# A change to a kernel

A Trainium2 kernel in Tile for eight cores. Each change is traced through the code before it is run; then its result is given, and at the end why.

## The inputs

From the reference program:

~~~python
D_MODEL = 1024
BATCH = 1
SEQ = 512
DEPTH = 1
DEC_BATCH = 1
DEC_SEQ = 256
PAST_LEN = 128
HEAD_DIM = 64
N_HEADS_A = 8
N_HEADS_B = 4
N_HEADS_TOTAL = N_HEADS_A + N_HEADS_B
DILATED_BRANCHES = ((128, 1), (512, 4), (2048, 16))
A_WIDTH = N_HEADS_A * HEAD_DIM
B_QK_WIDTH = N_HEADS_B * 2 * HEAD_DIM
B_V_WIDTH = N_HEADS_B * 2 * HEAD_DIM
IN_WIDTH = 3 * A_WIDTH + 2 * B_QK_WIDTH + B_V_WIDTH
MIX_WIDTH = A_WIDTH + B_V_WIDTH
NUM_BUCKETS = 32
MAX_DISTANCE = 1024
Q_BLOCK = 128
N_KEYS = 128
N_EXPERTS = N_KEYS * N_KEYS
PEER_HEADS = 8
D_KEY = 256
D_KEY_HALF = D_KEY // 2
PEER_TOPK = 16
TOKEN_CHUNK = 128
NORM_EPS = 1e-6
NEG_INF = -1e30
ATTN_SCALE = HEAD_DIM ** -0.5
kernel_name = 'hymba_dilated_diff_peer_encoder'
_drawn_inputs = setup_float32
def setup_float32(seed: int = 0) -> dict:
    key = jax.random.key(0)
    ks = jax.random.split(key, 20)
    f32 = jnp.float32
    def gain(k, shape):
        return 1.0 + 0.01 * jax.random.normal(k, shape, f32)
    return {
        'x_prompt': jax.random.normal(ks[0], (BATCH, SEQ, D_MODEL), f32),
        'x_sample': jax.random.normal(ks[1], (DEC_BATCH, DEC_SEQ, D_MODEL), f32),
        'rel_bias': 0.1 * jax.random.normal(ks[2], (NUM_BUCKETS, N_HEADS_TOTAL), f32),
        'attn_norm_g': gain(ks[3], (DEPTH, D_MODEL)),
        'w_in': jax.random.normal(ks[4], (DEPTH, D_MODEL, IN_WIDTH), f32) * D_MODEL ** -0.5,
        'q_norm_a': gain(ks[5], (DEPTH, HEAD_DIM)),
        'k_norm_a': gain(ks[6], (DEPTH, HEAD_DIM)),
        'q_norm_b': gain(ks[7], (DEPTH, HEAD_DIM)),
        'k_norm_b': gain(ks[8], (DEPTH, HEAD_DIM)),
        'lambda_q1': 0.1 * jax.random.normal(ks[9], (DEPTH, HEAD_DIM), f32),
        'lambda_k1': 0.1 * jax.random.normal(ks[10], (DEPTH, HEAD_DIM), f32),
        'lambda_q2': 0.1 * jax.random.normal(ks[11], (DEPTH, HEAD_DIM), f32),
        'lambda_k2': 0.1 * jax.random.normal(ks[12], (DEPTH, HEAD_DIM), f32),
        'diff_norm_g': gain(ks[13], (DEPTH, 2 * HEAD_DIM)),
        'w_out': jax.random.normal(ks[14], (DEPTH, MIX_WIDTH, D_MODEL), f32) * MIX_WIDTH ** -0.5,
        'ffn_norm_g': gain(ks[15], (DEPTH, D_MODEL)),
        'peer_w_q': jax.random.normal(ks[16], (DEPTH, D_MODEL, PEER_HEADS * D_KEY), f32) * D_MODEL ** -0.5,
        'peer_sub_keys': jax.random.normal(ks[17], (DEPTH, 2, N_KEYS, D_KEY_HALF), f32) * D_KEY_HALF ** -0.5,
        'peer_u': jax.random.normal(ks[18], (DEPTH, N_EXPERTS, D_MODEL), f32) * D_MODEL ** -0.5,
        'peer_v': jax.random.normal(ks[19], (DEPTH, N_EXPERTS, D_MODEL), f32) * D_MODEL ** -0.5,
    }
def setup_float32(seed=0):
    import zlib
    import numpy as np
    out = dict(_drawn_inputs(seed))
    spreads = {}
    factors = {'attn_norm_g': 6.214,
     'q_norm_a': 8.0,
     'k_norm_a': 8.0,
     'q_norm_b': 8.0,
     'k_norm_b': 8.0,
     'lambda_q1': 7.3,
     'lambda_k1': 8.0,
     'diff_norm_g': 8.0,
     'ffn_norm_g': 8.0,
     'peer_w_q': 4.334,
     'peer_sub_keys': 4.288,
     'peer_u': 4.779,
     'peer_v': 4.278,
     'lambda_q2': 8.0,
     'lambda_k2': 8.0}
    for name, (base, spread) in spreads.items():
        noise = np.random.default_rng([zlib.crc32(name.encode()), seed]).standard_normal(out[name].shape)
        drawn = base * np.exp(spread * noise) if base else spread * noise
        out[name] = __import__('jax').numpy.asarray(drawn.astype(out[name].dtype))
    for name, factor in factors.items():
        out[name] = (out[name] * factor).astype(out[name].dtype)
    return out
def setup_inputs():
    return {k: jnp.asarray(v).astype(jnp.bfloat16) for k, v in setup_float32(0).items()}
~~~

## The kernel

This version passes the check below.

~~~python
import math
import numpy as np
import ml_dtypes
import concourse.bass as bass
from concourse import mybir
F32 = mybir.dt.float32
BF = mybir.dt.bfloat16
HF = mybir.dt.float16
I32 = mybir.dt.int32
ACT = mybir.ActivationFunctionType
ALU = mybir.AluOpType
AX = mybir.AxisListType
GROUPS = [list(range(8))]
NEG = -3.0e38
def input_shard_spec():
    return {}
def _bucket(d):
    n = np.abs(d)
    large = 8 + (
        np.log(np.maximum(n, 1).astype(np.float32) / np.float32(8))
        / np.float32(math.log(1024 / 8)) * np.float32(8)
    ).astype(np.int32)
    large = np.minimum(large, 15)
    return (d > 0).astype(np.int32) * 16 + np.where(n < 8, n, large)
def _consts():
    d = 512 - np.arange(1024)
    onehot = np.zeros((34, 1024), np.float32)
    onehot[_bucket(d), np.arange(1024)] = -1.0
    a = np.abs(d)
    cnt = (a <= 64) * 1.0 + ((d % 4 == 0) & (a <= 256)) + (d % 16 == 0)
    logc = np.where(cnt > 0, -np.log(np.maximum(cnt, 1)), 1e30).astype(np.float32)
    onehot[32] = logc.astype(ml_dtypes.bfloat16).astype(np.float32)
    onehot[33] = np.where(cnt > 0, logc - onehot[32], 0.0)
    ident = np.eye(128, dtype=np.float32)
    bf = ml_dtypes.bfloat16
    return onehot.astype(bf), ident.astype(bf)
ET = mybir.EngineType
def _bc(ap, shape):
    return ap.to_broadcast(list(shape))
def kernel(tc, ins, outs):
    nc = tc.nc
    V, S, G, T, Y = nc.vector, nc.scalar, nc.gpsimd, nc.tensor, nc.sync
    c_oh, c_id = _consts()
    d_oh = nc.inline_tensor(c_oh, name="c_oh")
    d_id = nc.inline_tensor(c_id, name="c_id")
    tv_d = nc.dram_tensor("tv_scratch", [2, 1024], F32)
    xs_d = nc.dram_tensor("xs_scratch", [16, 1024], HF)
    pid = nc.sync.partition_id()
    from contextlib import ExitStack
    es = ExitStack()
    P = es.enter_context(tc.tile_pool(name="pers", bufs=1))
    psm = es.enter_context(tc.psum_pool(name="psm", bufs=4))
    pst = es.enter_context(tc.psum_pool(name="pst", bufs=2))
    psa = es.enter_context(tc.psum_pool(name="psa", bufs=1))
    qs = ExitStack()
    W = qs.enter_context(tc.tile_pool(name="wqp", bufs=1, side="right"))
    w_q = W.tile([128, 8, 2048], BF, name="w_q")
    w_out = W.tile([128, 8, 1024], BF, name="w_out")
    ident = P.tile([128, 128], BF, name="ident")
    uT = P.tile([128, 16, 8, 128], BF, name="uT")
    XA = P.tile([128, 8, 768], HF, name="XA")
    ident16 = P.tile([128, 128], HF, name="ident16")
    early = ExitStack()
    E = early.enter_context(tc.tile_pool(name="early", bufs=1))
    E2 = early.enter_context(tc.tile_pool(name="early2", bufs=3))
    xs = ExitStack()
    EX = xs.enter_context(tc.tile_pool(name="xw", bufs=1, side="right"))
    EX2 = xs.enter_context(tc.tile_pool(name="xw2", bufs=2, side="right"))
    KT = (E.tile([128, 4, 4, 128], BF, name="KTp"), E.tile([128, 2, 4, 128], BF, name="KTs"))
    QT = (E.tile([128, 2, 4, 128], BF, name="QTp"), E.tile([128, 2, 2, 128], BF, name="QTs"))
    VV = E.tile([128, 6, 192], HF, name="VV")
    O = E.tile([128, 6, 192], F32, name="O")
    ALL = tc.manual_schedule(engines={ET.PE, ET.Activation, ET.DVE, ET.Pool, ET.SP})
    ALL.__enter__()
    uTf = uT[:].rearrange("p n k t -> p (n k t)")
    x_sb = uTf[:, 0:6144].rearrange("p (b c) -> p b c", b=6)
    w_raw = uTf[:, 6144:9728].rearrange("p (k c) -> p k c", k=8)
    junk = uTf[:, 10240:11264]
    x_own = uTf[0:96, 11264:12288]
    xT = XA[:].rearrange("p r m -> p (r m)").bitcast(BF).rearrange("p (b k t) -> p b k t", b=6, k=8)
    w_hi = EX.tile([128, 8, 256], BF, name="w_hi")
    w_lo = EX.tile([128, 8, 256], BF, name="w_lo")
    w_v = EX.tile([128, 8, 192], HF, name="w_v")
    tv = O[0:2].rearrange("p b c -> p (b c)")[:, 0:1024]
    oh = KT[1][0:34].rearrange("p a b t -> p (a b t)")[:, 0:1024]
    w3 = ins["w_in"][0].rearrange("(k p) c -> p k c", p=128)
    g8 = EX.tile([8, 128], BF, name="g8")
    rb = EX.tile([34, 2], BF, name="rb")
    g8b = EX.tile([8, 128], BF, name="g8b")
    gnb = EX.tile([128, 4, 64], BF, name="gnb")
    lam4 = EX.tile([96, 4, 64], BF, name="lam4")
    dgb = EX.tile([96, 128], BF, name="dgb")
    keys = EX.tile([128, 2, 128], BF, name="keys")
    def xload(blk):
        nme, r0 = ("x_prompt", blk * 128) if blk < 4 else ("x_sample", (blk - 4) * 128)
        Y.dma_start(out=x_sb[:, blk, :], in_=ins[nme][0, r0:r0 + 128, :])
    order = (0, 1, 2, 3, 4, 5)
    S.dma_start(out=ident[:], in_=d_id[:, :])
    S.dma_start(out=x_sb[:, order[0], :], in_=ins["x_prompt"][0, 0:128, :])
    S.dma_start(out=g8[:], in_=ins["attn_norm_g"][0].rearrange("(k p) -> k p", p=128))
    for (dst, base) in ((0, 0), (64, 512), (128, 1536), (192, 2048)):
        Y.dma_start(out=w_raw[:, :, dst:dst + 64], in_=w3[:, :, bass.ds(pid * 64 + base, 64)])
    xload(order[1])
    Y.dma_start(out=w_raw[:, :, 256:320], in_=w3[:, :, bass.ds(pid * 64 + 1024, 64)])
    Y.dma_start(out=w_raw[:, :, 320:448], in_=w3[:, :, bass.ds((pid // 2) * 128 + 2560, 128)])
    Y.dma_start(out=oh, in_=d_oh[:, :])
    Y.dma_start(out=rb[0:32, 0:1], in_=ins["rel_bias"][:, bass.ds(pid, 1)])
    Y.dma_start(out=rb[0:32, 1:2], in_=ins["rel_bias"][:, bass.ds((pid // 2) + 8, 1)])
    for i, nme in enumerate(("q_norm_a", "q_norm_b", "k_norm_a", "k_norm_b")):
        Y.dma_start(out=gnb[:, i, :], in_=ins[nme][0:1, :].partition_broadcast(128))
    for blk in order[2:]:
        xload(blk)
    Y.dma_start(out=g8b[:], in_=ins["ffn_norm_g"][0].rearrange("(k p) -> k p", p=128))
    Y.dma_start(out=x_own[0:64, :], in_=ins["x_prompt"][0, bass.ds(pid * 64, 64), :])
    Y.dma_start(out=x_own[64:96, :], in_=ins["x_sample"][0, bass.ds(pid * 32, 32), :])
    Y.dma_start(out=keys[:], in_=ins["peer_sub_keys"][0].rearrange("z n k -> n z k"))
    for i, nme in enumerate(("lambda_q1", "lambda_k1", "lambda_q2", "lambda_k2")):
        Y.dma_start(out=lam4[:, i, :], in_=ins[nme][0:1, :].partition_broadcast(96))
    Y.dma_start(out=dgb[:], in_=ins["diff_norm_g"][0:1, :].partition_broadcast(96))
    cneg = P.tile([128, 8], F32, name="cneg")
    G.memset(cneg[:], -0.5)
    G.memset(rb[32:34, 0:1], 1.0)
    G.memset(rb[32:34, 1:2], 0.0)
    iota_i = P.tile([128, 128], I32, name="iota_i")
    G.iota(iota_i[:], pattern=[[1, 128]], base=0, channel_multiplier=0)
    ones = P.tile([128, 128], F32, name="ones")
    G.memset(ones[:], 1.0)
    iota_f = EX.tile([128, 128], F32, name="iota_f")
    G.tensor_copy(out=iota_f[:], in_=iota_i[:])
    iota_r = P.tile([128, 128, 16], BF, name="iota_r")
    gT = E.tile([128, 16], F32, name="gT")
    def gtrans(src, c0):
        pg = pst.tile([128, 8], BF, name="tp")
        T.transpose(pg[:], src[:], ident[0:8, 0:8])
        V.tensor_copy(out=gT[:, c0:c0 + 8], in_=pg[:])
    def evac32(out, in_):
        V.tensor_scalar(out=out, in0=in_, scalar1=0, scalar2=None, op0=ALU.bitwise_or)
    ssx = E.tile([128, 6], F32, name="ssx")
    rsx = E.tile([128, 6], F32, name="rsx")
    epx = E.tile([128, 6], F32, name="epx")
    msx = E.tile([128, 6], F32, name="msx")
    xp = {}
    def xtrans(blk):
        pt = xp[blk] = pst.tile([128, 8, 128], BF, name="tp")
        for k in range(8):
            T.transpose(pt[:, k, :], x_sb[:, blk, k * 128:(k + 1) * 128], ident[:])
    def xevac(blk):
        evac32(xT[:, blk].rearrange("p k t -> p (k t)").bitcast(I32),
               xp[blk][:].rearrange("p k t -> p (k t)").bitcast(I32))
    def xstat(blk):
        S.activation(junk, x_sb[:, blk, :], ACT.Square, accum_out=ssx[:, blk:blk + 1])
        b = slice(blk, blk + 1)
        G.tensor_scalar(out=msx[:, b], in0=ssx[:, b], scalar1=1.0 / 1024, scalar2=1e-6, op0=ALU.mult, op1=ALU.add)
        G.tensor_scalar(out=epx[:, b], in0=msx[:, b], scalar1=1e-6, scalar2=None, op0=ALU.mult)
        G.tensor_tensor(out=rsx[:, b], in0=msx[:, b], in1=cneg[:, 0:1], op=ALU.pow)
    def rsqrt0(out, x):
        y = out.bitcast(I32)
        V.tensor_scalar(out=y, in0=x.bitcast(I32), scalar1=1, scalar2=None, op0=ALU.logical_shift_right)
        V.tensor_scalar(out=y, in0=y, scalar1=-1, scalar2=1597463007, op0=ALU.mult, op1=ALU.add)
    def newton(out, y0, x, shape):
        t = E2.tile(shape, F32, name="rs_t", bufs=1)
        for y in (y0, out):
            V.tensor_tensor(out=t[:], in0=y, in1=y, op=ALU.mult)
            V.scalar_tensor_tensor(out=t[:], in0=t[:], scalar=-0.5, in1=x, op0=ALU.mult, op1=ALU.mult)
            V.scalar_tensor_tensor(out=out, in0=t[:], scalar=1.5, in1=y, op0=ALU.add, op1=ALU.mult)
    gnf = EX.tile([128, 4, 64], F32, name="gnf")
    gg = EX.tile([128, 4, 64], F32, name="gg")
    pj, rqs, qks, tmps = {}, {}, {}, {}
    pv = {}
    def proj_qk(blk, k0=0, k1=8):
        if k0 == 0:
            pj[blk] = psm.tile([128, 256], F32, name="mm")
        for k in range(k0, k1):
            T.matmul(pj[blk][:], xT[:, blk, k, :], w_hi[:, k, :], start=(k == 0), stop=False)
            T.matmul(pj[blk][:], xT[:, blk, k, :], w_lo[:, k, :], start=False, stop=(k == 7))
    def proj_v(blk):
        pv[blk] = psm.tile([128, 192], F32, name="mm")
        for k in range(8):
            T.matmul(pv[blk][:], xT[:, blk, k, :], w_v[:, k, :], start=(k == 0), stop=(k == 7))
    def post_q1(blk):
        ps4 = pj[blk][:, 0:256].rearrange("p (g c) -> p g c", g=4)
        sq = EX2.tile([128, 4, 64], F32, name="sq")
        S.activation(sq[:], ps4, ACT.Square)
        ss = EX2.tile([128, 4], F32, name="ss")
        V.tensor_reduce(out=ss[:], in_=sq[:], axis=AX.X, op=ALU.add)
        s2 = EX2.tile([128, 4], F32, name="s2")
        G.tensor_scalar(out=s2[:], in0=ss[:], scalar1=1.0 / 64, scalar2=epx[:, blk:blk + 1], op0=ALU.mult, op1=ALU.add)
        rqs[blk] = EX2.tile([128, 4], F32, name="rq")
        G.tensor_tensor(out=rqs[blk][:], in0=s2[:], in1=cneg[:, 0:4], op=ALU.pow)
        tmps[blk] = EX2.tile([128, 4, 64], F32, name="qf")
        V.tensor_tensor(out=tmps[blk][:], in0=ps4, in1=gg[:], op=ALU.mult)
    def post_v(blk):
        S.activation(VV[:, blk, :], pv[blk][:], ACT.Copy, scale=rsx[:, blk:blk + 1])
    def post_q2(blk):
        qf = tmps[blk]
        V.tensor_tensor(out=qf[:], in0=qf[:], in1=_bc(rqs[blk][:].unsqueeze(2), [128, 4, 64]), op=ALU.mult)
        qf4 = qf[:].rearrange("p (a t) c -> p a t c", a=2)
        qk = qks[blk] = EX2.tile([128, 2, 6, 64], BF, name="qk")
        S.copy(out=qk[:, :, 0:4:2, :], in_=qf4)
        V.tensor_tensor(out=qk[:, :, 1:5:3, :], in0=qf4, in1=qk[:, :, 0:4:2, :], op=ALU.subtract)
        G.tensor_copy(out=qk[:, :, 3:6:2, :], in_=qk[:, :, 2:5:2, :])
    qp = {}
    def qktrans(blk):
        pt = qp[blk] = pst.tile([128, 6, 128], BF, name="tp")
        qkf = qks[blk][:].rearrange("p a s c -> p (a s c)")
        for s in range(6):
            T.transpose(pt[:, s, :], qkf[:, s * 128:(s + 1) * 128], ident[:])
    def qkevac(blk):
        pti = qp[blk][:].bitcast(I32)
        q, kb = (0, blk) if blk < 4 else (1, blk - 4)
        evac32(KT[q][:, kb].rearrange("p (a t) c -> p a t c", a=2).bitcast(I32),
               pti.rearrange("p (a t) c -> p a t c", a=2)[:, :, 1:3, :])
        ns, nb = (2, 4) if q == 0 else (4, 2)
        for a in range(2):
            evac32(QT[q][:, a].bitcast(I32).rearrange("p b (s j) -> p s b j", j=8)[:, ns * kb:ns * kb + ns],
                   pti[:, 3 * a, :].rearrange("p (s b j) -> p s b j", s=ns, b=nb))
    nlam = E.tile([96, 1], F32, name="nlam")
    dg = E.tile([96, 128], F32, name="dg")
    keysT = P.tile([128, 2, 128], BF, name="keysT")
    xoT = E.tile([128, 8, 96], BF, name="xoT")
    def consts1():
        lp = EX.tile([96, 2, 64], F32, name="lp")
        V.tensor_tensor(out=lp[:], in0=lam4[:, 0:4:2, :], in1=lam4[:, 1:4:2, :], op=ALU.mult)
        ls = EX.tile([96, 2], F32, name="ls")
        V.tensor_reduce(out=ls[:], in_=lp[:], axis=AX.X, op=ALU.add)
        le = EX.tile([96, 2], F32, name="le")
        S.activation(le[:], ls[:], ACT.Exp)
        V.scalar_tensor_tensor(out=nlam[:], in0=le[:, 1:2], scalar=-0.2, in1=le[:, 0:1], op0=ALU.add, op1=ALU.subtract)
        G.tensor_scalar(out=dg[:], in0=dgb[:], scalar1=0.8, scalar2=None, op0=ALU.mult)
    def consts2():
        gtrans(g8b, 8)
        pk = pst.tile([128, 2, 128], BF, name="tp")
        for z in range(2):
            T.transpose(pk[:, z, :], keys[:, z, :], ident[:])
        evac32(keysT[:].bitcast(I32), pk[:].bitcast(I32))
        po_ = pst.tile([128, 8, 96], BF, name="tp")
        for k in range(8):
            T.transpose(po_[:, k, :], x_own[:, k * 128:(k + 1) * 128], ident[0:96, 0:96])
        evac32(xoT[:].bitcast(I32), po_[:].bitcast(I32))
    tp_p = E.tile([128, 2, 560], F32, name="tp_p")
    tp_s = E.tile([128, 2, 272], F32, name="tp_s")
    NU = 6
    def toep(tile, a, n, o0, ln):
        v = tile[:, a, n - 1 - o0:n - o0]
        return bass.AP(v.tensor, v.offset, [list(v.ap[0]), [-1, ln]])
    units = [(0, u // 2, u % 2) for u in range(7)] + [(1, 0, 0), (0, 3, 1), (1, 0, 1), (1, 1, 0), (1, 1, 1)]
    SEQ = ((0, 512, 4, tp_p, 560), (512, 256, 2, tp_s, 272))
    st = {}
    def at_s(u):
        seq, b, a = units[u]
        t0, ln, nb, tpt, nT = SEQ[seq]
        qT = QT[seq][:, a, b, :]
        ps = psm.tile([128, 512], F32, name="mm")
        T.matmul(ps[:, 0:ln], qT, KT[seq][:, :, 2 * a, :], start=True, stop=False)
        T.matmul(ps[:, 0:ln], qT, KT[seq][:, :, 2 * a + 1, :], start=False, stop=True)
        sc = E2.tile([128, 512], F32, name="sc")
        mn = E2.tile([128, 1], F32, name="mn")
        o0 = (nb - 1 - b) * 16
        V.tensor_tensor_reduce(out=sc[:, 0:ln], in0=ps[:, 0:ln], in1=toep(tpt, a, nT, o0, ln), scale=1.0,
                               scalar=-NEG, op0=ALU.add, op1=ALU.min, accum_out=mn[:])
        pe = E2.tile([128, 512], HF, name="pe")
        z = E2.tile([128, 1], F32, name="z", bufs=4)
        S.activation(pe[:, 0:ln], sc[:, 0:ln], ACT.Exp, bias=mn[:], scale=-1.0, accum_out=z[:])
        st[u] = [pe, z]
    def at_t(u):
        seq, b, a = units[u]
        ln = SEQ[seq][1]
        pe, z = st[u]
        nk = ln // 128
        pt = pst.tile([128, 4, 128], HF, name="tp")
        for k in range(nk):
            T.transpose(pt[:, k, :], pe[:, k * 128:(k + 1) * 128], ident16[:])
        pT = E2.tile([128, 4, 128], HF, name="pT")
        evac32(pT[:, 0:nk, :].bitcast(I32), pt[:, 0:nk, :].bitcast(I32))
        rz = E2.tile([128, 1], F32, name="rz")
        V.reciprocal(out=rz[:], in_=z[:])
        st[u] = [pT, rz]
    def at_v(u):
        seq, b, a = units[u]
        t0, ln = SEQ[seq][0:2]
        nk = ln // 128
        pT, rz = st[u]
        w = 128 if a else 64
        c0 = 64 if a else 0
        po = psa.tile([128, 128], F32, name=f"y{u % 2}")
        for k in range(nk):
            T.matmul(po[:, 0:w], pT[:, k, :], VV[:, t0 // 128 + k, c0:c0 + w], start=(k == 0), stop=(k == nk - 1))
        S.activation(O[:, seq * 4 + b, c0:c0 + w], po[:, 0:w], ACT.Copy, scale=rz[:])
    un = {}
    def uload(n):
        un[n] = E2.tile([128, 1024], BF, name="un", bufs=NU)
        Y.dma_start(out=un[n][:], in_=ins["peer_u"][0, bass.ds(pid * 2048 + n * 128, 128), :])
    def utrans(n, on_dve, pool=None):
        pt = (pool or pst).tile([128, 8, 128], BF, name="mm" if pool else "tp")
        for k in range(8):
            T.transpose(pt[:, k, :], un[n][:, k * 128:(k + 1) * 128], ident[:])
        if on_dve:
            evac32(uT[:, n].rearrange("p k t -> p (k t)").bitcast(I32), pt[:].rearrange("p k t -> p (k t)").bitcast(I32))
        else:
            S.copy(out=uT[:, n], in_=pt[:])
        if n + NU < 16:
            uload(n + NU)
    def wprep(k):
        if k in (2, 5):
            G.tensor_scalar(out=w_hi[:, k, :], in0=w_raw[:, k, 0:256], scalar1=gT[:, k:k + 1], scalar2=None, op0=ALU.mult)
        else:
            S.activation(w_hi[:, k, :], w_raw[:, k, 0:256], ACT.Copy, scale=gT[:, k:k + 1])
        V.scalar_tensor_tensor(out=w_lo[:, k, :], in0=w_raw[:, k, 0:256], scalar=gT[:, k:k + 1],
                               in1=w_hi[:, k, :], op0=ALU.mult, op1=ALU.subtract)
    def vprep():
        for k in range(8):
            if k % 2:
                S.activation(w_v[:, k, :], w_raw[:, k, 256:448], ACT.Copy, scale=gT[:, k:k + 1])
            else:
                V.tensor_scalar(out=w_v[:, k, :], in0=w_raw[:, k, 256:448], scalar1=gT[:, k:k + 1], scalar2=None,
                                op0=ALU.mult)
    o = order
    zero = EX.tile([128, 256], BF, name="zero")
    V.memset(zero[:], 0.0)
    def warm_pe(n):
        pz = psm.tile([128, 256], F32, name="mm")
        for _ in range(n):
            T.matmul(pz[:], zero[:, 0:128], zero[:], start=True, stop=True)
    warm_pe(13)
    gtrans(g8, 0)
    G.tensor_copy(out=ident16[:], in_=ident[:])
    xtrans(o[0])
    xevac(o[0])
    warm_pe(13)
    xstat(o[0])
    G.memset(gg[:], 1.0)
    for k in range(4):
        wprep(k)
    proj_qk(o[0], 0, 4)
    xtrans(o[1])
    for k in range(4, 8):
        wprep(k)
    proj_qk(o[0], 4, 8)
    xevac(o[1])
    G.tensor_copy(out=gnf[:], in_=gnb[:])
    G.tensor_tensor(out=gg[:, 1:4:2, :], in0=gnf[:, 0:2, :], in1=gnf[:, 2:4, :], op=ALU.mult)
    G.tensor_scalar(out=gg[:, 1:4:2, :], in0=gg[:, 1:4:2, :], scalar1=-0.125, scalar2=None, op0=ALU.mult)
    vprep()
    post_q1(o[0])
    proj_qk(o[1])
    xstat(o[1])
    for h in range(2):
        pb = psa.tile([2, 512], F32, name=f"y{h}")
        T.matmul(pb[:], rb[:], oh[:, h * 512:(h + 1) * 512], start=True, stop=True)
        if h:
            V.tensor_copy(out=tv[:, 512:1024], in_=pb[:])
        else:
            S.copy(out=tv[:, 0:512], in_=pb[:])
    Y.dma_start(out=tv_d[:, :], in_=tv)
    for (tile, n, st_, x0) in ((tp_p, 560, 64, 1), (tp_s, 272, 32, 257)):
        for s_ in range(8):
            src = bass.AP(tv_d, x0 + st_ * s_, [[1, 16], [1024, 2], [1, n]])
            Y.dma_start(out=tile[16 * s_:16 * s_ + 16, :, :], in_=src)
    for n in range(NU):
        uload(n)
    for k in range(0, 8, 4):
        Y.dma_start(out=w_out[:, k:k + 4, :],
                    in_=ins["w_out"][0, k * 128:(k + 4) * 128, :].rearrange("(k p) c -> p k c", p=128))
    for k in range(8):
        Y.dma_start(out=w_q[:, k, :], in_=ins["peer_w_q"][0, k * 128:(k + 1) * 128, :])
    proj_v(o[0])
    post_q2(o[0])
    xtrans(o[2])
    post_v(o[0])
    xevac(o[2])
    post_q1(o[1])
    xstat(o[2])
    proj_v(o[1])
    qktrans(o[0])
    qkevac(o[0])
    def step(t):
        if t < 12:
            at_s(t)
        if 0 <= t - 2 < 12:
            at_t(t - 2)
        if 0 <= t - 3 < 12:
            at_v(t - 3)
    for i in range(2, 6):
        b, prev = o[i], o[i - 1]
        post_q2(prev)
        post_v(prev)
        proj_qk(b)
        if i < 5:
            xtrans(o[i + 1])
            xevac(o[i + 1])
        post_q1(b)
        if i < 5:
            xstat(o[i + 1])
        if i == 5:
            step(2)
        qktrans(prev)
        qkevac(prev)
        if i == 5:
            step(3)
            post_q2(b)
        proj_v(b)
        if i == 2:
            consts2()
        if i == 3:
            consts1()
        if i == 4:
            step(0)
            step(1)
        if i == 5:
            step(4)
    post_v(o[5])
    qktrans(o[5])
    step(5)
    qkevac(o[5])
    step(6)
    G.tensor_copy(out=iota_r[:], in_=_bc(iota_f[:].unsqueeze(2), [128, 128, 16]))
    xs.close()
    ms = ExitStack()
    EM = ms.enter_context(tc.tile_pool(name="mid", bufs=1, side="right", reuse_waits="tile"))
    for t in range(7, 12 + 3):
        step(t)
        if t == 11:
            utrans(0, False, psm)
        if t == 13:
            utrans(1, True, psm)
    OR = EM.tile([96, 8, 192], F32, name="OR")
    with tc.collective(replica_groups=GROUPS, shared_outs=[OR[0:64], OR[64:96]], sems=2) as cc:
        incs = [cc.remote_dma_broadcast_einops(OR[16 * b0:16 * b1], O[:, b0:b1, :], remote_sem=cc.sems[i],
                                               rearrange="R (S j) b c -> S (b j) R c", sizes={"S": 8, "j": 16})
                for i, (b0, b1) in enumerate(((0, 4), (4, 6)))]
        cc.wait_inc(cc.sems[0], incs[0], acquire=[OR[0:64]])
        cc.wait_inc(cc.sems[1], incs[1], acquire=[OR[64:96]])
    utrans(2, True)
    utrans(3, False)
    utrans(4, True, psm)
    ohi = [EM.tile([96, 512], HF, name=f"ohi{i}") for i in range(2)]
    ob = EM.tile([96, 4, 128], F32, name="ob")
    S.copy(out=ohi[0][:].rearrange("p (h c) -> p h c", h=8), in_=OR[:, :, 0:64])
    V.scalar_tensor_tensor(out=ob[:], in0=OR[:, 1:8:2, 64:192], scalar=nlam[:], in1=OR[:, 0:8:2, 64:192],
                           op0=ALU.mult, op1=ALU.add)
    oTs = [EM.tile([128, 4, 96], HF, name=f"oT{i}") for i in range(2)]
    def otrans(half):
        pt = psm.tile([128, 4, 96], HF, name="mm")
        for k in range(4):
            T.transpose(pt[:, k, :], ohi[half][:, k * 128:(k + 1) * 128], ident16[0:96, 0:96])
        evac32(oTs[half][:].bitcast(I32), pt[:].bitcast(I32))
    otrans(0)
    obj = E.tile([96, 128], F32, name="obj")
    obt = E.tile([96, 4], F32, name="obt")
    for h in range(4):
        V.tensor_tensor_reduce(out=obj[:], in0=ob[:, h, :], in1=ob[:, h, :], scale=1.0 / 128, scalar=1e-6,
                               op0=ALU.mult, op1=ALU.add, accum_out=obt[:, h:h + 1])
    utrans(5, False)
    obr = E.tile([96, 4], F32, name="obr")
    G.tensor_tensor(out=obr[:], in0=obt[:], in1=cneg[0:96, 0:4], op=ALU.pow)
    px = [psm.tile([128, 4, 96], F32, name="mm") for _ in range(2)]
    def x1mm(h, k0, k1):
        if k0 == 0:
            T.matmul(px[h][:], ident[:], xoT[:, 4 * h:4 * h + 4, :], start=True, stop=False)
        for d4 in range(4):
            d = 4 * h + d4
            for k in range(k0, k1):
                T.matmul(px[h][:, d4, :], w_out[:, k, d * 128:(d + 1) * 128], oTs[k // 4][:, k % 4, :], start=False,
                         stop=(k == 7 and d4 == 3))
    x1mm(0, 0, 4)
    x1mm(1, 0, 4)
    ohB = ohi[1][:].rearrange("p (h c) -> p h c", h=4)
    obd = EM.tile([96, 4, 128], F32, name="obd")
    V.tensor_tensor(out=obd[:], in0=ob[:], in1=_bc(dg[:].unsqueeze(1), [96, 4, 128]), op=ALU.mult)
    for h in range(4):
        if h % 2:
            S.activation(ohB[:, h, :], obd[:, h, :], ACT.Copy, scale=obr[:, h:h + 1])
        else:
            V.tensor_scalar(out=ohB[:, h, :], in0=obd[:, h, :], scalar1=obr[:, h:h + 1], scalar2=None, op0=ALU.mult)
    utrans(6, False)
    utrans(7, False)
    otrans(1)
    x1mm(0, 4, 8)
    x1mm(1, 4, 8)
    x1T = EM.tile([128, 8, 96], F32, name="x1T")
    x1g = EM.tile([128, 8, 96], F32, name="x1g")
    sqT = EM.tile([128, 8, 96], F32, name="sqT")
    sqs = EM.tile([128, 2, 96], F32, name="sqs")
    for h in range(2):
        S.activation(sqT[:, 4 * h:4 * h + 4, :], px[h][:], ACT.Square)
    for h in range(2):
        V.tensor_reduce(out=sqs[:, h, :], in_=sqT[:, 4 * h:4 * h + 4, :].rearrange("p k i -> p i k"), axis=AX.X,
                        op=ALU.add)
    for h in range(2):
        V.tensor_tensor(out=x1g[:, 4 * h:4 * h + 4, :], in0=px[h][:],
                        in1=_bc(gT[:, 8 + 4 * h:12 + 4 * h].unsqueeze(2), [128, 4, 96]), op=ALU.mult)
    for n in range(8, 12):
        utrans(n, False)
    for h in range(2):
        S.copy(out=x1T[:, 4 * h:4 * h + 4, :], in_=px[h][:])
    pn = psm.tile([128, 96], F32, name="mm")
    for h in range(2):
        T.matmul(pn[:], ones[:], sqs[:, h, :], start=(h == 0), stop=(h == 1))
    pn1 = psm.tile([96, 1], F32, name="mm")
    for h in range(2):
        T.matmul(pn1[:], sqs[:, h, :], ones[:, 0:1], start=(h == 0), stop=(h == 1))
    for n in range(12, 15):
        utrans(n, False)
    msT = EM.tile([128, 96], F32, name="msT")
    V.tensor_scalar(out=msT[:], in0=pn[:], scalar1=1.0 / 1024, scalar2=1e-6, op0=ALU.mult, op1=ALU.add)
    rs0 = EM.tile([128, 96], F32, name="rs0")
    rsqrt0(rs0[:], msT[:])
    XQ = [P.tile([128, 4, 96], HF, name=f"XQ{h}") for h in range(2)]
    for h in range(2):
        V.tensor_tensor(out=XQ[h][:], in0=x1g[:, 4 * h:4 * h + 4, :], in1=_bc(rs0[:].unsqueeze(1), [128, 4, 96]), op=ALU.mult)
    rsT = EM.tile([128, 96], F32, name="rsT")
    newton(rsT[:], rs0[:], msT[:], [128, 96])
    XN = P.tile([128, 8, 80], HF, name="XN")
    XAf = XA[:].rearrange("p r m -> p (r m)")
    XAh = [XAf[:, h * 2560:(h + 1) * 2560].rearrange("p (r m) -> p r m", r=8) for h in range(2)]
    with tc.collective(replica_groups=GROUPS, shared_outs=XAh, sems=2) as cc:
        for h in range(2):
            hs = slice(4 * h, 4 * h + 4)
            V.tensor_tensor(out=XN[:, hs], in0=x1g[:, hs, 0:80], in1=_bc(rsT[:, 0:80].unsqueeze(1), [128, 4, 80]),
                            op=ALU.mult)
            inc = cc.remote_dma_broadcast_einops(XAh[h], XN[:, hs].rearrange("p k i -> p (k i)"),
                                                 remote_sem=cc.sems[h], repeat="R p m -> S p R m")
        for h in range(2):
            cc.wait_inc(cc.sems[h], inc, acquire=[XAh[h]])
    XNs = EM.tile([128, 8, 16], HF, name="XNs")
    V.tensor_tensor(out=XNs[:], in0=x1g[:, :, 80:96], in1=_bc(rsT[:, 80:96].unsqueeze(1), [128, 8, 16]), op=ALU.mult)
    mst = EM.tile([96, 1], F32, name="mst")
    V.tensor_scalar(out=mst[:], in0=pn1[:], scalar1=1.0 / 1024, scalar2=1e-6, op0=ALU.mult, op1=ALU.add)
    rt0 = EM.tile([96, 1], F32, name="rt0")
    rsqrt0(rt0[:], mst[:])
    V.tensor_tensor(out=mst[:], in0=mst[:], in1=rt0[:], op=ALU.mult)
    V.tensor_tensor(out=mst[:], in0=mst[:], in1=rt0[:], op=ALU.mult)
    rst = P.tile([96, 1], F32, name="rst")
    G.tensor_tensor(out=rst[:], in0=mst[:], in1=cneg[0:96, 0:1], op=ALU.pow)
    X1P = P.tile([128, 2, 5, 16, 8], BF, name="X1P")
    x1v = x1T[:, :, 0:80].rearrange("p h (b j) -> p b j h", j=16)
    G.tensor_copy(out=X1P[:, 0], in_=x1v)
    G.tensor_tensor(out=X1P[:, 1], in0=x1v, in1=X1P[:, 0], op=ALU.subtract)
    x1s = P.tile([128, 8, 16], F32, name="x1s")
    G.tensor_copy(out=x1s[:], in_=x1T[:, :, 80:96])
    SP = EM.tile([96, 16, 128], F32, name="SP")
    M = P.tile([96, 8, 2, 16], F32, name="M")
    qg = {}
    def qmm(grp):
        pq = psm.tile([128, 4, 96], F32, name="mm")
        for i in range(4):
            pz = grp * 4 + i
            for k in range(8):
                T.matmul(pq[:, i, :], w_q[:, k, pz * 128:(pz + 1) * 128], XQ[k // 4][:, k % 4, :], start=(k == 0), stop=(k == 7))
        qg[grp] = EM.tile([128, 4, 96], HF, name=f"qh{grp % 2}")
        S.copy(out=qg[grp][:], in_=pq[:])
    def qscore(grp):
        pss = psm.tile([96, 4, 128], F32, name="mm")
        for i in range(4):
            T.matmul(pss[:, i, :], qg[grp][:, i, :], keysT[:, i % 2, :], start=True, stop=True)
        V.scalar_tensor_tensor(out=SP[:, grp * 4:grp * 4 + 4, :].bitcast(I32), in0=pss[:].bitcast(I32), scalar=-128,
                               in1=_bc(iota_i[0:96, :].unsqueeze(1), [96, 4, 128]),
                               op0=ALU.bitwise_and, op1=ALU.bitwise_or)
    def top16(rows, wks, fill):
        for (m, r), wk in zip(rows, wks):
            V.max(out=m[:, 0:8], in_=r)
        for (m, r), wk in zip(rows, wks):
            V.match_replace(out=wk[:], in_to_replace=m[:, 0:8], in_values=r, imm_value=fill)
        for (m, r), wk in zip(rows, wks):
            V.max(out=m[:, 8:16], in_=wk[:])
    wks = [EM.tile([96, 128], F32, name=f"wk{i}") for i in range(4)]
    def qtop(grp):
        top16([(M[:, pz // 2, pz % 2, :], SP[:, pz, :]) for pz in range(grp * 4, grp * 4 + 4)], wks, NEG)
    qmm(0)
    qmm(1)
    qscore(0)
    qmm(2)
    qtop(0)
    qscore(1)
    qmm(3)
    pxn = pst.tile([16, 8, 128], HF, name="tp")
    for k in range(8):
        T.transpose(pxn[:, k, :], XNs[:, k, :], ident16[:])
    qtop(1)
    qscore(2)
    utrans(15, False)
    warm = EM.tile([1, 8], F32, name="warm")
    S.activation(warm[:], cneg[0:1, :], ACT.Gelu)
    xr = EM.tile([16, 1024], HF, name="xr")
    S.copy(out=xr[:], in_=pxn[:].rearrange("t k d -> t (k d)"))
    Y.dma_start(out=xs_d[:, :], in_=xr[:])
    qtop(2)
    qscore(3)
    qtop(3)
    early.close()
    late = ExitStack()
    L = late.enter_context(tc.tile_pool(name="late", bufs=1, reuse_waits="tile"))
    L2 = late.enter_context(tc.tile_pool(name="late2", bufs=2, reuse_waits="tile"))
    ms.close()
    tk = ExitStack()
    TK = tk.enter_context(tc.tile_pool(name="topk", bufs=1, side="right", reuse_waits="tile"))
    NB, NX = 2, 3
    xb = {}
    def xbload(i):
        xb[i] = L2.tile([128, NB, 1024], HF, name="xb", bufs=NX)
        Y.dma_start(out=xb[i][:], in_=xs_d[i * NB:(i + 1) * NB, :].partition_broadcast(128))
    for i in range(NX):
        xbload(i)
    v_sb = L.tile([128, 16, 1024], BF, name="v_sb")
    def vload(n):
        G.tensor_copy(out=v_sb[0:1, n:n + 4, 0:1], in_=XA[0:1, 0, 0:4].unsqueeze(2))
        Y.dma_start(out=v_sb[:, n:n + 4, :],
                    in_=ins["peer_v"][0, bass.ds(pid * 2048 + n * 128, 512), :].rearrange("(n p) d -> p n d", p=128))
    for n in range(0, 16, 4):
        vload(n)
    A = L.tile([128, 16, 640], BF, name="A")
    XA5 = [a.rearrange("p r (k b j) -> p k b r j", k=4, b=5) for a in XAh]
    def ustage(n):
        for b0, nb in ((0, 3), (3, 2)):
            ps = psm.tile([128, 384], F32, name="mm")
            for k in range(8):
                T.matmul(ps[:, 0:nb * 128].rearrange("p (b r j) -> p b r j", b=nb, r=8), uT[:, n, k, :],
                         XA5[k // 4][:, k % 4, b0:b0 + nb], start=(k == 0), stop=(k == 7))
            S.activation(A[:, n, b0 * 128:(b0 + nb) * 128], ps[:, 0:nb * 128], ACT.Gelu)
    for n in range(4):
        ustage(n)
    IDX = TK.tile([96, 8, 2, 16], I32, name="IDX")
    V.tensor_scalar(out=IDX[:], in0=M[:].bitcast(I32), scalar1=127, scalar2=None, op0=ALU.bitwise_and)
    MS = TK.tile([96, 8, 2, 16], F32, name="MS")
    V.tensor_scalar(out=MS[:], in0=M[:], scalar1=rst[:], scalar2=None, op0=ALU.mult)
    EF = TK.tile([96, 8, 2, 16], F32, name="EF")
    V.tensor_copy(out=EF[:], in_=IDX[:])
    V.tensor_scalar(out=EF[:, :, 0, :], in0=EF[:, :, 0, :], scalar1=128.0, scalar2=None, op0=ALU.mult)
    cand = TK.tile([96, 8, 50], F32, name="cand")
    ec = TK.tile([96, 8, 50], F32, name="ec")
    segs, off = [], 0
    for i in range(5):
        n = 16 // (i + 1)
        segs.append((off, i, 1, n))
        off += n
    segs.append((off, 5, 3, 2))
    segs.append((off + 6, 8, 8, 1))
    for (eng, dst, src) in ((V, cand, MS), (G, ec, EF)):
        for (o, i, ni, n) in segs:
            shp = [96, 8, ni, n]
            eng.tensor_tensor(out=dst[:, :, o:o + ni * n].rearrange("p h (i j) -> p h i j", i=ni),
                              in0=_bc(src[:, :, 0, i:i + ni].unsqueeze(3), shp),
                              in1=_bc(src[:, :, 1, 0:n].unsqueeze(2), shp), op=ALU.add)
    CM = TK.tile([96, 8, 16], F32, name="CM")
    wk2 = [TK.tile([96, 50], F32, name=f"wk2{i}") for i in range(4)]
    for p in range(0, 8, 4):
        top16([(CM[:, q, :], cand[:, q, :]) for q in range(p, p + 4)], wk2, NEG)
    w1 = TK.tile([96, 8, 50], F32, name="w1")
    mk = TK.tile([96, 8, 50], F32, name="mk")
    sh = [96, 8, 50]
    V.tensor_tensor(out=w1[:], in0=cand[:], in1=_bc(CM[:, :, 0:1], sh), op=ALU.subtract)
    S.activation(w1[:], w1[:], ACT.Exp)
    V.tensor_tensor(out=mk[:], in0=cand[:], in1=_bc(CM[:, :, 15:16], sh), op=ALU.is_ge)
    V.tensor_tensor(out=w1[:], in0=w1[:], in1=mk[:], op=ALU.mult)
    zz = TK.tile([96, 8], F32, name="zz")
    V.tensor_reduce(out=zz[:], in_=w1[:], axis=AX.X, op=ALU.add)
    V.reciprocal(out=zz[:], in_=zz[:])
    V.tensor_scalar(out=zz[:], in0=zz[:], scalar1=0.499, scalar2=None, op0=ALU.mult)
    V.tensor_tensor(out=w1[:], in0=w1[:], in1=_bc(zz[:].unsqueeze(2), sh), op=ALU.mult)
    V.tensor_tensor(out=ec[:], in0=ec[:], in1=mk[:], op=ALU.mult)
    V.tensor_tensor(out=w1[:], in0=w1[:], in1=ec[:], op=ALU.add)
    K16 = TK.tile([96, 8, 16], F32, name="K16")
    for p in range(0, 8, 4):
        top16([(K16[:, q, :], w1[:, q, :]) for q in range(p, p + 4)], wk2, -1.0)
    kf = K16[:].rearrange("p h k -> p (h k)")
    ei = TK.tile([96, 128], I32, name="ei")
    V.tensor_copy(out=ei[:], in_=kf)
    ef = TK.tile([96, 128], F32, name="ef")
    V.tensor_copy(out=ef[:], in_=ei[:])
    dec = TK.tile([96, 3, 128], BF, name="dec")
    V.tensor_tensor(out=ef[:], in0=kf, in1=ef[:], op=ALU.subtract)
    V.tensor_scalar(out=dec[:, 2, :], in0=ef[:], scalar1=1.0 / 0.499, scalar2=None, op0=ALU.mult)
    i12 = TK.tile([96, 2, 128], I32, name="i12")
    V.tensor_scalar(out=i12[:, 0, :], in0=ei[:], scalar1=7, scalar2=None, op0=ALU.logical_shift_right)
    V.tensor_scalar(out=i12[:, 1, :], in0=ei[:], scalar1=127, scalar2=None, op0=ALU.bitwise_and)
    V.tensor_copy(out=dec[:, 0:2, :], in_=i12[:])
    for n in range(4, 9):
        ustage(n)
    pd = pst.tile([128, 3, 96], BF, name="tp")
    for i in range(3):
        T.transpose(pd[:, i, :], dec[:, i, :], ident[0:96, 0:96])
    dT = L.tile([128, 3, 96], BF, name="dT")
    V.tensor_copy(out=dT[:], in_=pd[:])
    ixf = L.tile([128, 16], F32, name="ixf")
    V.scalar_tensor_tensor(out=ixf[:], in0=dT[:, 0, 80:96], scalar=128.0, in1=dT[:, 1, 80:96], op0=ALU.mult, op1=ALU.add)
    eidx = L.tile([128, 16], I32, name="eidx")
    V.tensor_copy(out=eidx[:], in_=ixf[:])
    tk.close()
    qs.close()
    R0 = late.enter_context(tc.tile_pool(name="ga", bufs=1, side="right", reuse_waits="tile"))
    RG = late.enter_context(tc.tile_pool(name="ug", bufs=6, side="right", reuse_waits="tile"))
    RP = late.enter_context(tc.tile_pool(name="udp", bufs=2, side="right", reuse_waits="tile"))
    ohs = ExitStack()
    R2 = ohs.enter_context(tc.tile_pool(name="oneh", bufs=2, side="right", reuse_waits="tile"))
    GA = [R0.tile([128, 8, 256], BF, name=f"GA{b}") for b in range(5)]
    av = L.tile([128, 16], F32, name="av")
    wv = L.tile([128, 16], HF, name="wv")
    ug = {}
    VG = uT[:].rearrange("p n k t -> p n (k t)")
    def ugather(t):
        ug[t] = RG.tile([128, 1024], BF, name="ug")
        G.indirect_dma_start(out=ug[t][:], out_offset=None, in_=ins["peer_u"][0],
                             in_offset=bass.IndirectOffsetOnAxis(ap=eidx[:, t:t + 1], axis=0))
    def vgather(t):
        G.indirect_dma_start(out=VG[:, t % 16, :], out_offset=None, in_=ins["peer_v"][0],
                             in_offset=bass.IndirectOffsetOnAxis(ap=eidx[:, t:t + 1], axis=0))
    def udot(t):
        pr = RP.tile([128, 1024], HF, name="pr")
        x = xb[t // NB][:, t % NB, :]
        if t % 2:
            V.tensor_tensor(out=pr[:], in0=ug[t][:], in1=x, op=ALU.mult)
            S.activation(pr[:], pr[:], ACT.Copy, accum_out=av[:, t:t + 1])
        else:
            V.tensor_tensor_reduce(out=pr[:], in0=ug[t][:], in1=x, scale=1.0, scalar=0.0,
                                   op0=ALU.mult, op1=ALU.add, accum_out=av[:, t:t + 1])
        if t % NB == NB - 1 and t // NB + NX < 16 // NB:
            xbload(t // NB + NX)
    def vweights(t0, n):
        ga = RP.tile([128, 16], F32, name="ga")
        S.activation(ga[:, 0:n], av[:, t0:t0 + n], ACT.Gelu)
        V.tensor_tensor(out=wv[:, t0:t0 + n], in0=ga[:, 0:n], in1=dT[:, 2, 80 + t0:80 + t0 + n], op=ALU.mult)
    ohv = {}
    def onehots(b):
        sh3 = [128, 128, 16]
        o1 = R2.tile(sh3, BF, name="o1")
        o2 = R2.tile(sh3, BF, name="o2")
        bs = slice(16 * b, 16 * b + 16)
        V.tensor_tensor(out=o2[:], in0=iota_r[:], in1=_bc(dT[:, 1, bs].unsqueeze(1), sh3), op=ALU.is_equal)
        V.tensor_tensor(out=o2[:], in0=o2[:], in1=_bc(dT[:, 2, bs].unsqueeze(1), sh3), op=ALU.mult)
        V.tensor_tensor(out=o1[:], in0=iota_r[:], in1=_bc(dT[:, 0, bs].unsqueeze(1), sh3), op=ALU.is_equal)
        ohv[b] = (o1, o2)
    def gates(b):
        o1, o2 = ohv[b]
        Gs = R2.tile([128, 128, 16], BF, name="Gs")
        for t4 in range(4):
            pgm = psm.tile([128, 4, 128], F32, name="mm")
            for i in range(4):
                t = t4 * 4 + i
                T.matmul(pgm[:, i, :], o2[:, :, t], o1[:, :, t], start=True, stop=True)
            S.copy(out=Gs[:, :, t4 * 4:t4 * 4 + 4], in_=pgm[:].rearrange("p t n -> p n t"))
        with tc.collective(replica_groups=GROUPS, shared_outs=[GA[b][:]], sems=1) as cc:
            inc = cc.remote_dma_broadcast_einops(GA[b][:], Gs[:].rearrange("p n j -> p (n j)"), remote_sem=cc.sems[0],
                                                 rearrange="R p (S m) -> S p R m", sizes={"S": 8})
            cc.wait_inc(cc.sems[0], inc, acquire=[GA[b][:]])
    for t in range(6):
        ugather(t)
    onehots(0)
    onehots(1)
    ustage(9)
    ustage(10)
    gates(0)
    vgather(0)
    vgather(1)
    ustage(11)
    onehots(2)
    gates(1)
    vgather(2)
    vgather(3)
    ustage(12)
    onehots(3)
    gates(2)
    ustage(13)
    onehots(4)
    gates(3)
    ustage(14)
    gates(4)
    for t in range(4, 13):
        vgather(t)
    ustage(15)
    A6 = A[:].rearrange("p n (b r j) -> p b n r j", b=5, r=8)
    ohs.close()
    F = late.enter_context(tc.tile_pool(name="fin", bufs=1, side="right", reuse_waits="tile"))
    XR = F.tile([128, 4, 128], F32, name="XR")
    F2 = late.enter_context(tc.tile_pool(name="fin2", bufs=2, side="right", reuse_waits="tile"))
    for b0, nb in ((0, 4),):
        pxr = psa.tile([128, 512], F32, name="y0")
        for b in range(nb):
            for hl in range(2):
                T.matmul(pxr[:, b * 128:(b + 1) * 128], X1P[:, hl, b0 + b].rearrange("p j h -> p (j h)"), ident[:],
                         start=(hl == 0), stop=(hl == 1))
        S.copy(out=XR[:, b0:b0 + nb].rearrange("p b m -> p (b m)"), in_=pxr[:, 0:nb * 128])
    Hs, Pbs, PRs = {}, {}, {}
    def hmul(b, n0=0, n1=16):
        if n0 == 0:
            Hs[b] = F2.tile([128, 16, 128], BF, name="H")
        V.tensor_tensor(out=Hs[b][:, n0:n1].rearrange("p n (r j) -> p n r j", r=8), in0=A6[:, b, n0:n1],
                        in1=GA[b][:].rearrange("p r (n j) -> p n r j", n=16)[:, n0:n1], op=ALU.mult)
    def vmm(b, h):
        if h == 0:
            Pbs[b] = F2.tile([128, 1024], BF, name="Pb")
        if b == 4 and h:
            for c0 in (512, 768):
                ps = psm.tile([128, 256], F32, name="mm")
                for n in range(16):
                    T.matmul(ps[:], Hs[b][:, n, :], v_sb[:, n, c0:c0 + 256], start=(n == 0), stop=(n == 15))
                S.copy(out=Pbs[b][:, c0:c0 + 256], in_=ps[:])
            return
        ps = psm.tile([128, 512], F32, name="mm")
        for n in range(16):
            T.matmul(ps[:], Hs[b][:, n, :], v_sb[:, n, h * 512:(h + 1) * 512], start=(n == 0), stop=(n == 15))
        S.copy(out=Pbs[b][:, h * 512:(h + 1) * 512], in_=ps[:])
    def exchange(b):
        pat, kw = "R (S j) (h m) -> S (j h) R m", {"S": 8, "h": 8}
        PRs[b] = F2.tile([128, 8, 128], BF, name="PR")
        with tc.collective(replica_groups=GROUPS, shared_outs=[PRs[b][:]], sems=1) as cc:
            inc = cc.remote_dma_broadcast_einops(PRs[b][:], Pbs[b][:], remote_sem=cc.sems[0], rearrange=pat, sizes=kw)
            cc.wait_inc(cc.sems[0], inc, acquire=[PRs[b][:]])
    def reduce_block(b):
        yo = F2.tile([128, 128], BF, name="yo")
        if b < 4:
            ysum = F2.tile([128, 128], F32, name="ysum")
            V.tensor_reduce(out=ysum[:], in_=PRs[b][:].rearrange("p r m -> p m r"), axis=AX.X, op=ALU.add)
            V.tensor_tensor(out=yo[:], in0=ysum[:], in1=XR[:, b, :], op=ALU.add)
        else:
            py = psa.tile([128, 128], F32, name="y0")
            for hl in range(2):
                T.matmul(py[:], X1P[:, hl, b].rearrange("p j h -> p (j h)"), ident[:], start=(hl == 0), stop=False)
            for r in range(8):
                T.matmul(py[:], ident[:], PRs[b][:, r, :], start=False, stop=(r == 7))
            V.tensor_copy(out=yo[:], in_=py[:])
        YA = F2.tile([128, 1024], BF, name="YA")
        with tc.collective(replica_groups=GROUPS, shared_outs=[YA[:]], sems=1) as cc:
            inc = cc.remote_dma_broadcast_einops(YA[:], yo[:], remote_sem=cc.sems[0],
                                                 repeat="R (j h) m -> S (R j) (h m)", sizes={"h": 8})
            cc.wait_inc(cc.sems[0], inc, acquire=[YA[:]])
        dp = outs[0][0].rearrange("(r b j) d -> b r j d", r=8, b=4)
        ds = outs[1][0].rearrange("(r b j) d -> b r j d", r=8, b=2)
        Y.dma_start(out=dp[b] if b < 4 else ds[b - 4], in_=YA[:])
    ysp = psa.tile([128, 8, 16], F32, name="y1")
    def vsparse(t):
        for k in range(8):
            T.matmul(ysp[:, k, t:t + 1], VG[:, t % 16, k * 128:(k + 1) * 128], wv[:, t:t + 1], start=True, stop=True)
    def store_sparse():
        yb = F.tile([128, 8, 16], BF, name="yb")
        V.tensor_tensor(out=yb[:], in0=ysp[:], in1=x1s[:], op=ALU.add)
        ys = F.tile([16, 1024], BF, name="ys")
        for h in range(2):
            pt = pst.tile([16, 4, 128], BF, name="tp")
            for k in range(4):
                T.transpose(pt[:, k, :], yb[:, 4 * h + k, :], ident[:])
            (S.copy if h else V.tensor_copy)(out=ys[:, h * 512:(h + 1) * 512], in_=pt[:].rearrange("t k d -> t (k d)"))
        YS = F.tile([64, 8, 256], BF, name="YS")
        with tc.collective(replica_groups=GROUPS, shared_outs=[YS[:]], sems=1) as cc:
            inc = cc.remote_dma_broadcast_einops(YS[:], ys[:], remote_sem=cc.sems[0],
                                                 repeat="R p (h m) -> S (p h) R m", sizes={"h": 4})
            cc.wait_inc(cc.sems[0], inc, acquire=[YS[:]])
        Y.dma_start(out=outs[1][0].rearrange("(r b j) (h m) -> b (j h) r m", r=8, b=2, h=4)[1], in_=YS[:])
    def udots(t0, t1):
        for t in range(t0, t1):
            udot(t)
            if t + 6 < 16:
                ugather(t + 6)
    hmul(0, 0, 8)
    udots(0, 4)
    for t in range(13, 16):
        vgather(t)
    hmul(0, 8, 14)
    hmul(0, 14, 16)
    for b in range(5):
        vmm(b, 0)
        if b < 4:
            hmul(b + 1)
        if b < 3:
            udots(4 + 4 * b, 8 + 4 * b)
        if b == 2:
            vweights(0, 16)
        if b:
            reduce_block(b - 1)
        if b == 4:
            for t in range(8):
                vsparse(t)
        vmm(b, 1)
        exchange(b)
    for t in range(8, 16):
        vsparse(t)
    store_sparse()
    reduce_block(4)
    ALL.__exit__(None, None, None)
    late.close()
    es.close()
~~~

## The check

Each version is built for the chip and then run in the instruction-level simulator with its race detector on. The run must end, and the outputs must be finite and agree with the reference within bounds. A version can fail by a data race, a semaphore race, a deadlock, NaN or inf, wrong values, a read of memory that it has not written, or a refusal by the build. The simulator fills memory that was never written with NaN and refuses most reads of bytes that still belong to an earlier tile. Tile gives a tile its slot at its first write; tiles of one tag take their slots in the order in which the code first writes them, while other ready work may be reordered; a deadlock over slots is found when the kernel is built. The race detector takes semaphore waits and drains, with what follows from them, as order. Queue order serves between TensorE's matmuls and transposes, except in the row-tile case below; on another engine it does not order a compute instruction's write after an earlier compute instruction's read, whatever the distance. It also counts as data races, when nothing orders them, two engines on one PSUM bank and 32-partition quadrant, reads included; two matmuls from different row tiles of one tiling mode into one bank and quadrant; and two Pool instructions in which different Q7 cores both read or both write the same 16 partitions, the cores being counted from each operand's start partition. A wait on an engine's compute instruction covers its earlier compute instructions. Most reads of SBUF or PSUM bytes last written under another tensor's name are refused, padding included.

## Change 1, to the kernel above

~~~diff
--- before.py
+++ after.py
@@ -473,8 +473,8 @@
         else:
             V.tensor_scalar(out=ohB[:, h, :], in0=obd[:, h, :], scalar1=obr[:, h:h + 1], scalar2=None, op0=ALU.mult)
     utrans(6, False)
-    utrans(7, False)
     otrans(1)
+    utrans(7, True)
     x1mm(0, 4, 8)
     x1mm(1, 4, 8)
     x1T = EM.tile([128, 8, 96], F32, name="x1T")
@@ -489,17 +489,15 @@
     for h in range(2):
         V.tensor_tensor(out=x1g[:, 4 * h:4 * h + 4, :], in0=px[h][:],
                         in1=_bc(gT[:, 8 + 4 * h:12 + 4 * h].unsqueeze(2), [128, 4, 96]), op=ALU.mult)
-    for n in range(8, 12):
+    for n in range(8, 10):
         utrans(n, False)
-    for h in range(2):
-        S.copy(out=x1T[:, 4 * h:4 * h + 4, :], in_=px[h][:])
     pn = psm.tile([128, 96], F32, name="mm")
     for h in range(2):
         T.matmul(pn[:], ones[:], sqs[:, h, :], start=(h == 0), stop=(h == 1))
     pn1 = psm.tile([96, 1], F32, name="mm")
     for h in range(2):
         T.matmul(pn1[:], sqs[:, h, :], ones[:, 0:1], start=(h == 0), stop=(h == 1))
-    for n in range(12, 15):
+    for n in range(10, 12):
         utrans(n, False)
     msT = EM.tile([128, 96], F32, name="msT")
     V.tensor_scalar(out=msT[:], in0=pn[:], scalar1=1.0 / 1024, scalar2=1e-6, op0=ALU.mult, op1=ALU.add)
@@ -522,6 +520,8 @@
                                                  remote_sem=cc.sems[h], repeat="R p m -> S p R m")
         for h in range(2):
             cc.wait_inc(cc.sems[h], inc, acquire=[XAh[h]])
+    for h in range(2):
+        S.copy(out=x1T[:, 4 * h:4 * h + 4, :], in_=px[h][:])
     XNs = EM.tile([128, 8, 16], HF, name="XNs")
     V.tensor_tensor(out=XNs[:], in0=x1g[:, :, 80:96], in1=_bc(rsT[:, 80:96].unsqueeze(1), [128, 8, 16]), op=ALU.mult)
     mst = EM.tile([96, 1], F32, name="mst")
@@ -567,11 +567,14 @@
     def qtop(grp):
         top16([(M[:, pz // 2, pz % 2, :], SP[:, pz, :]) for pz in range(grp * 4, grp * 4 + 4)], wks, NEG)
     qmm(0)
+    utrans(12, False)
     qmm(1)
     qscore(0)
     qmm(2)
     qtop(0)
     qscore(1)
+    utrans(13, False)
+    utrans(14, False)
     qmm(3)
     pxn = pst.tile([16, 8, 128], HF, name="tp")
     for k in range(8):
~~~

### Trace

1. The hunks in diff order.
- Hunk 1: `utrans(7, False)` becomes `utrans(7, True)` after `otrans(1)`. It touches a "tp" bank of `pst`, `un[7]`, `uT[:, 7]`, and moves the evacuation from ACT to DVE.
- Hunk 2: the loop 8..11 is cut to 8, 9, the two `x1T` copies leave, and 10, 11 replace 12..14 after `pn1`. It touches the `psm` tag "mm" and the lifetime of `px`.
- Hunk 3: the `x1T` copies return after the XN collective.
- Hunk 4: `utrans(12)` goes after `qmm(0)`, and 13, 14 after `qscore(1)`, with "tp" banks.

2. Hunk 1 operands. `evac32` reads `pt` as I32, 512 words per partition, and writes `uT[:, 7]` as 512 words in SBUF. `utrans(1, True, psm)` and `utrans(2, True)` already have this shape. PE order is transposes 6, `otrans(1)`, transposes 7. DVE does the otrans evacuation, then u7; neither needs anything later. `x1mm(0, 4, 8)` needs only `oTs[1]`. No cycle arises.

3. Does the later u7 disturb the `un` ring? With NU = 6, `utrans(n)` ends with `uload(n + 6)` while n + 6 < 16. u7 loads 13, u8 loads 14, u9 loads 15; u10 to u14 load nothing. Load order stays 13, 14, 15, and `un[13]` takes the slot released by u7's transposes. u12, u13 and u14 read tiles loaded earlier in the code. `early.close()` still follows `utrans(15)`.

4. Aliases in `uT`. `w_raw` ends at column 9728, `junk` spans 10240..11264 (n = 10), and `x_own` spans 11264..12288 (n = 11). The instructions that use them (`wprep`, `vprep`, `xstat`, `consts2`) all lie in the first phase. n = 12..14 have no alias there. The first `ustage(12)` is far below hunk 4, so every column is written before it is read.

5. The main question is `psm`, four "mm" slots. `px[0]` and `px[1]` hold two from `x1mm(0, 0, 4)` on. `otrans(1)` takes a third and gives it up at its `evac32`. `pn` takes one, held until `msT`; `pn1` takes one, held until `mst`. Before the change, `px` ended before `pn`; now its last readers come after the collective. Live at `pn1`'s first write: `px[0]`, `px[1]`, `pn`, `pn1`, exactly four, with the `otrans(1)` tile already released in code order.

6. Could `pn1` be bound to `px[0]`'s slot by strict rotation? Sequence: px0 = s, px1 = s+1, otrans = s+2, pn = s+3, pn1 = s+4 = s. PE would then wait at `pn1` for an ACT copy that sits behind the ACT copies of u10 and u11, whose transposes follow `pn1` on PE: a cycle. Tile allocates slots from a free pool rather than by fixed turn, so `pn1` can take the slot that the otrans evacuation freed. That evacuation precedes `x1mm(0, 4, 8)`, upstream of `pn`. The cycle does not form under that allocation.

7. The next "mm" demand is `qmm(0)`. By then `msT` has read `pn`, the moved copies have read `px`, and `mst` has read `pn1`, all earlier in code. `qmm(1)`, `qscore(0)`, `qmm(2)` keep their order.

8. `x1T` readers: `G.tensor_copy(out=X1P[:, 0], in_=x1v)`, the subtraction, and `x1s`. All follow the moved `S.copy`. The collective sends `XN`, built from `x1g` and `rsT`, so it needs no `x1T`; even if ACT sat behind its wait, the wait could be met. `px` contents survive, since no matmul without `px` as output targets those banks while the tiles live.

9. Bank conflicts: DVE reads `px` for `x1g` and ACT reads it later for `x1T`; Tile serializes two engines on one bank, and the PSUM page of the Trainium skill requires that order even between reads.

10. Hunk 4, "tp" with two slots. PE order: qmm0, u12, qmm1, qscore0, qmm2, qscore1, u13, u14, qmm3, pxn, qscore2, u15. ACT order: qh copy 0, u12, copies 1 and 2, u13, u14, copy 3, u15, `xr`. `pxn` takes one slot after u13's copy, u15 the other after u14's; `xr` reads `pxn` afterwards. Both queues agree, and `qg` tags are reused after `qscore(0)` and `qscore(1)` as before.

11. Ranking: data flow is unchanged, and waits on moved tiles are derived by Tile. The riskiest new access is `pn1`'s first matmul with both `px` banks held; it is closed by `evac32(oTs[half]...)` freeing the fourth slot from the pool. A deadlock is the leftover risk if slots turned strictly. The forecast is a pass.

Verdict before the run: it passes the check (chance of passing: 77 in 100).

### Result

The version passed the check.

## Why change 1 passed

A near version read memory that it had not written, or went out of bounds:

~~~text
concourse.bass_interp.WorkerFailure: Worker process crashed during simulation: 1 (exit code 1), 5 (exit code 1), 6 (exit code 1)
Worker 1 raised RuntimeError: Attempt to read data for sbuf tensor x1T_1212 (id: 182) accessed memory that's potentially conflicting with
- sq_628 (line 182, id: 80)
- ss_630 (line 184, id: 81)
- s2_632 (line 186, id: 82)
~~~

From that version to this one:

~~~diff
--- before.py
+++ after.py
@@ -521,4 +521,6 @@
         for h in range(2):
             cc.wait_inc(cc.sems[h], inc, acquire=[XAh[h]])
+    for h in range(2):
+        S.copy(out=x1T[:, 4 * h:4 * h + 4, :], in_=px[h][:])
     XNs = EM.tile([128, 8, 16], HF, name="XNs")
     V.tensor_tensor(out=XNs[:], in0=x1g[:, :, 80:96], in1=_bc(rsT[:, 80:96].unsqueeze(1), [128, 8, 16]), op=ALU.mult)
@@ -566,6 +568,4 @@
         top16([(M[:, pz // 2, pz % 2, :], SP[:, pz, :]) for pz in range(grp * 4, grp * 4 + 4)], wks, NEG)
     qmm(0)
-    for h in range(2):
-        S.copy(out=x1T[:, 4 * h:4 * h + 4, :], in_=px[h][:])
     utrans(12, False)
     qmm(1)
~~~

The place most easily broken is the gap between the writer and the first reader of `x1T`. The tile lives in `EM`, whose right-side pool was opened after `xs.close()`, so its bytes earlier held `xw2` tiles such as `sq`, `ss` and `s2`. The code's rule is program order: inside the manual schedule a read must be traced after the write that fills the tile.

The readers are `G.tensor_copy(out=X1P[:, 0], in_=x1v)`, the subtraction into `X1P[:, 1]`, and `G.tensor_copy(out=x1s[:], in_=x1T[:, :, 80:96])`. All three stand before `qmm(0)`. The near version placed `S.copy(out=x1T[:, 4 * h:4 * h + 4, :], in_=px[h][:])` after `qmm(0)`, behind its readers. Its message refuses a read of `x1T_1212` because the bytes still belong to `sq_628`, `ss_630` and `s2_632`; which of the three reads stopped first is not named, likely the first `G.tensor_copy`.

Here the copies stand after the XN collective and before `XNs`, hence ahead of all three. The collective does not hold ACT, since `cc.wait_inc` executes nothing by default, and its `acquire` buffers are only `XAh`. The longer life of `px` fits too: `px[0]`, `px[1]`, `pn` and `pn1` make exactly the four "mm" slots, and `px` is read out before `qmm(0)` asks for one.

On a chip. No chip run of this version is shown, and a pass in the simulator leaves that open.

The trace in hindsight. The forecast was right. Step 8 decided it: it lists the three `x1T` readers and places the moved copies ahead of them. Step 5's count of four "mm" tiles holds on recount. Step 6 rested on how slots are allocated, "Tile allocates slots from a free pool"; a fixed turn would have closed the cycle it describes, and the build would have reported it, so the pass agrees with the step, though no printed line names the slot that `pn1` took. Step 8 left open whether ACT sits behind the collective's wait; it does not, because the wait executes nothing. Step 11 named `pn1` as the riskiest access, while the near version's run shows the order of `x1T` write and read to be the place that actually broke.

To carry over. When a tile's only write is moved later past other code, list every reader of that tile and check that the write still precedes the first one; a read traced earlier finds the slot's former tiles. Then count the live slots of the source's tag over its longer life.
